# A change to a kernel

A Trainium2 kernel in Tile. Each change is traced through the code before it is run; then its result is given, and at the end why.

## The inputs

From the reference program:

~~~python
D_MODEL = 2048
BATCH = 1
SEQ = 256
DEPTH = 2
N_EVEN = (DEPTH + 1) // 2
N_ODD = DEPTH // 2
NORM_EPS = 1e-6
ATTN_GROUPS = ((128, 1), (512, 4), (2048, 16))
ATTN_HEADS_PER_GROUP = 8
ATTN_HEAD_DIM = 64
ATTN_BLOCK = 128
ATTN_GROUP_WIDTH = ATTN_HEADS_PER_GROUP * ATTN_HEAD_DIM
ATTN_QKV_WIDTH = 3 * len(ATTN_GROUPS) * ATTN_GROUP_WIDTH
ATTN_OUT_WIDTH = ATTN_GROUP_WIDTH
POOL_WINDOWS = (2, 4, 8, 16)
POOL_GROUP_WIDTH = D_MODEL // 16
POOL_WIDTH = len(POOL_WINDOWS) * POOL_GROUP_WIDTH
EVEN_IN_WIDTH = ATTN_QKV_WIDTH + POOL_WIDTH
EVEN_OUT_WIDTH = ATTN_OUT_WIDTH + POOL_WIDTH
SSM_EXPAND = 2
SSM_D_INNER = SSM_EXPAND * D_MODEL
SSM_HEAD_DIM = 64
SSM_HEADS = SSM_D_INNER // SSM_HEAD_DIM
SSM_GROUPS = 8
SSM_STATE = 128
SSM_CONV = 4
SSM_CHUNK = 128
SSM_CONV_DIM = SSM_D_INNER + 2 * SSM_GROUPS * SSM_STATE
SSM_IN_WIDTH = SSM_D_INNER + SSM_CONV_DIM + SSM_HEADS
FFN_HIDDEN = 4 * D_MODEL
kernel_name = "hybrid_dilated_attn_pool_ssd_adaln"
def setup_inputs(seed: int = 0) -> dict:
    key = jax.random.key(seed)
    ks = jax.random.split(key, 24)
    f32 = jnp.float32
    nrm = lambda k, shape, scale: jax.random.normal(k, shape, f32) * scale
    D = D_MODEL
    dt0 = jnp.exp(jax.random.uniform(ks[16], (N_ODD, SSM_HEADS), f32, minval=math.log(1e-3), maxval=math.log(1e-1)))
    return {
        "x": nrm(ks[0], (BATCH, SEQ, D), 1.0),
        "c": nrm(ks[1], (BATCH, D), 1.0),
        "ada_w": nrm(ks[2], (DEPTH, D, 6 * D), 0.5 * D ** -0.5),
        "ada_b": nrm(ks[3], (DEPTH, 6 * D), 0.02),
        "norm_mix": 1.0 + nrm(ks[4], (DEPTH, D), 0.02),
        "norm_ffn": 1.0 + nrm(ks[5], (DEPTH, D), 0.02),
        "ffn_w1": nrm(ks[6], (DEPTH, D, FFN_HIDDEN), D ** -0.5),
        "ffn_w2": nrm(ks[7], (DEPTH, FFN_HIDDEN, D), FFN_HIDDEN ** -0.5),
        "even_w_in": nrm(ks[8], (N_EVEN, D, EVEN_IN_WIDTH), D ** -0.5),
        "pool_w": nrm(ks[9], (N_EVEN, len(POOL_WINDOWS), POOL_GROUP_WIDTH, POOL_GROUP_WIDTH), POOL_GROUP_WIDTH ** -0.5),
        "pool_scale": 1.0 + nrm(ks[10], (N_EVEN, POOL_WIDTH), 0.02),
        "even_w_out": nrm(ks[11], (N_EVEN, EVEN_OUT_WIDTH, D), EVEN_OUT_WIDTH ** -0.5),
        "ssm_w_in": nrm(ks[12], (N_ODD, D, SSM_IN_WIDTH), D ** -0.5),
        "ssm_conv_w": nrm(ks[13], (N_ODD, SSM_CONV, SSM_CONV_DIM), SSM_CONV ** -0.5),
        "ssm_conv_b": nrm(ks[14], (N_ODD, SSM_CONV_DIM), 0.02),
        "ssm_dt_bias": dt0 + jnp.log(-jnp.expm1(-dt0)),
        "ssm_a_log": jnp.log(jax.random.uniform(ks[15], (N_ODD, SSM_HEADS), f32, minval=1.0, maxval=16.0)),
        "ssm_d": 1.0 + nrm(ks[17], (N_ODD, SSM_HEADS), 0.02),
        "ssm_norm": 1.0 + nrm(ks[18], (N_ODD, SSM_D_INNER), 0.02),
        "ssm_w_out": nrm(ks[19], (N_ODD, SSM_D_INNER, D), SSM_D_INNER ** -0.5),
        "final_norm": 1.0 + nrm(ks[20], (D,), 0.02),
    }
def setup_inputs(seed=0):
    import zlib
    import numpy as np
    out = dict(_drawn_inputs(seed))
    spreads = {}
    factors = {'norm_mix': 6.122,
     'norm_ffn': 4.403,
     'pool_scale': 8.0,
     'ssm_conv_b': 64.0,
     'ssm_d': 64.0,
     'ssm_norm': 64.0,
     'final_norm': 8.182}
    for name, (base, spread) in spreads.items():
        noise = np.random.default_rng([zlib.crc32(name.encode()), seed]).standard_normal(out[name].shape)
        drawn = base * np.exp(spread * noise) if base else spread * noise
        out[name] = __import__('jax').numpy.asarray(drawn.astype(out[name].dtype))
    for name, factor in factors.items():
        out[name] = (out[name] * factor).astype(out[name].dtype)
    return out
~~~

## The kernel

This version passes the check below. Parts that the changes do not touch are left out, as marked.

~~~python
from contextlib import ExitStack
import concourse.bass as bass
import concourse.tile as tile
from concourse import mybir
from concourse.masks import make_identity
from concourse._compat import with_exitstack
F32 = mybir.dt.float32
F32R = mybir.dt.float32r
AF = mybir.ActivationFunctionType
ALU = mybir.AluOpType
PSUM = bass.MemoryType.PSUM
DRAM = bass.MemoryType.DRAM
P = 128
T = 256
D = 2048
KT = D // P
EPS = 1e-6
GROUPS = 8
WINDOWS = (2, 4, 8, 16)
ALIGN, ROOM = 256, 16
MOVING, PAIR, THREE = (0, 0), (16, 0), (16, 16)
C_NMIX, C_NFFN, C_FIN, C_ADAB = 0, 32, 64, 80
C_PSCALE = C_ADAB + 192
C_CW = C_PSCALE + 4
C_CB = C_CW + 192
C_SNORM = C_CB + 48
C_DTB = C_SNORM + 32
C_ALOG = C_DTB + 1
C_SKIP = C_ALOG + 64
C_ALL = C_SKIP + 64
@with_exitstack
def trunk(ctx, tc, xin, cb, fin, adaT, par, m0, m1, tri_in, icnt, pw_in,
          wvq, wu, wqk, wo, sdt, sx, sz_in, swo, w1, w1w, w2, out):
    nc = tc.nc
    V, S, G, PE, SP = nc.vector, nc.scalar, nc.gpsimd, nc.tensor, nc.sync
    const = ctx.enter_context(tc.tile_pool(name="const", bufs=1))
    wp = ctx.enter_context(tc.tile_pool(name="weights", bufs=4))
    tp = ctx.enter_context(tc.tile_pool(name="temps", bufs=2))
    sp = ctx.enter_context(tc.tile_pool(name="small", bufs=4))
    accp = ctx.enter_context(tc.tile_pool(name="accp", bufs=5, space=PSUM))
    misc = ctx.enter_context(tc.tile_pool(name="miscp", bufs=3, space=PSUM))
    dram = ctx.enter_context(tc.tile_pool(name="scratch", bufs=1, space=DRAM))
    ones = const.tile([P, P], F32, name="ones")
    V.memset(ones, 1.0)
    x = [const.tile([P, D], F32, name=f"x{c}") for c in range(2)]
    cond = const.tile([P, D], F32, name="cond", tag="cond")
# ... lines 47 to 50 left out
    prm = const.tile([P, C_ALL], F32, name="prm")
# ... lines 52 to 54 left out
    tri = const.tile([P, P], F32, name="tri")
    SP.dma_start(tri, tri_in)
    ident = const.tile([P, P], F32, name="ident")
    make_identity(nc, ident)
    mhalf = const.tile([P, 2], F32, name="mhalf")
    V.memset(mhalf, -0.5)
    def xb(b, c):
        return x[c][:, b * 512:(b + 1) * 512]
    def pcol(c, n=1):
        return prm[:, c:c + n]
    SH1, SC1, G1, SH2, SC2, G2 = range(6)
    acc_ada = [const.tile([P, 96], F32, name=f"ada{l}") for l in range(2)]
    mod = [[const.tile([P, KT], F32, name=f"mod{l}_{i}") for i in range(6)] for l in range(2)]
    def ada_tile(l, i, kt):
        raw = wp.tile([P, D], F32, name="raw")
        SP.dma_start(raw, adaT[l, i * KT + kt])
        V.scalar_tensor_tensor(raw, raw, 1.0, cond, op0=ALU.mult, op1=ALU.mult,
                               accum_out=acc_ada[l][:, i * KT + kt:i * KT + kt + 1])
    def ada_finish(l, i, k0, n):
        src = acc_ada[l][:, i * KT + k0:i * KT + k0 + n]
        bias = pcol(C_ADAB + l * 96 + i * KT + k0, n)
        dst = mod[l][i][:, k0:k0 + n]
        if i in (SC1, SC2):
            tmp = sp.tile([P, 4], F32, name="adatmp")
            V.scalar_tensor_tensor(tmp[:, 0:n], src, 1.0, bias, op0=ALU.add, op1=ALU.add)
            V.tensor_tensor(dst, tmp[:, 0:n], pcol((C_NMIX if i == SC1 else C_NFFN) + l * KT + k0, n), op=ALU.mult)
        else:
            V.tensor_tensor(dst, src, bias, op=ALU.add)
    def ada_jobs(l, kinds, n=4):
        jobs = []
        for k0 in range(0, KT, n):
            for kt in range(k0, k0 + n):
                for i in kinds:
                    jobs.append((l, i, kt, n if kt == k0 + n - 1 else 0))
        return jobs
    def ada_run(job):
        l, i, kt, n = job
        ada_tile(l, i, kt)
        if n:
            ada_finish(l, i, kt + 1 - n, n)
            if i in (G1, G2) and kt == KT - 1:
                gate_row(l, i)
    gate, rows = [None], {}
    def gate_row(l, i):
        ps = misc.tile([P, 512], F32, name="mp")
        PE.transpose(ps[0:KT, 0:P], mod[l][i], ident)
        row = tp.tile([P, P], F32, name="grow", tag="corr", bufs=1)
        S.activation(row[0:KT], ps[0:KT, 0:P], AF.Copy)
        dr = dram.tile([KT, P], F32, name=f"g_dr{l}{i}")
        S.dma_start(dr, row[0:KT])
        rows[l, i] = dr
    def load_gate(l, i, tile):
        gate[0] = tile
        SP.dma_start(tile, rows[l, i].partition_broadcast(P))
    def gb(b, g=None):
        g = gate[0][:, b * 4:(b + 1) * 4, :] if g is None else g
        return g.rearrange("p k f -> p (k f)")
    class Feed:
        def __init__(self, jobs, slots, wait=0):
            self.jobs, self.rate = list(jobs), len(jobs) / slots
            self.credit = -wait * self.rate
        def tick(self):
            self.credit += self.rate
            while self.jobs and self.credit >= 1.0 - 1e-9:
                self.credit -= 1.0
                ada_run(self.jobs.pop(0))
        def drain(self, cond=lambda job: True):
            while self.jobs and cond(self.jobs[0]):
                ada_run(self.jobs.pop(0))
    feed = [Feed([], 1)]
    def load(ap, nk, width, off=MOVING):
        raw = wp.tile([P, D], F32, name="raw")
        SP.dma_start(raw[:, 0:nk * width], ap)
        half = nk // 2
        parts = [split(wp, raw[:, s * half * width:(s + 1) * half * width], half, off) for s in range(2)]
        feed[0].tick()
        return parts
    def split(pool, src, rows, off=MOVING):
        n = src.shape[1]
        hi, lo = (pool.tile([P, D // 2 + ROOM], F32R, name=name, align_bytes=ALIGN)[:, o:o + n] for name, o in zip(("hi", "lo"), off))
        S.activation(hi, src, AF.Copy)
        V.tensor_tensor(lo, src, hi.bitcast(F32), op=ALU.subtract)
        return hi.rearrange("p (k w) -> p k w", k=rows), lo.rearrange("p (k w) -> p k w", k=rows), rows
    class Stream:
        def __init__(self, aps, width):
            self.aps, self.width, self.halves, self.raw = aps, width, [], None
        def half(self, i):
            while len(self.halves) <= i:
                n = len(self.halves)
                ap, nk = self.aps[n // 2]
                if n % 2 == 0:
                    self.raw = wp.tile([P, D], F32, name="raw")
                    SP.dma_start(self.raw[:, 0:nk * self.width], ap)
                size = nk // 2 * self.width
                self.halves.append(split(wp, self.raw[:, (n % 2) * size:(n % 2 + 1) * size], nk // 2, PAIR))
                if n % 2:
                    feed[0].tick()
            return self.halves[i]
    def load_row(ap, pool):
        raw = pool.tile([P, D // 2], F32, name="rawh")
        SP.dma_start(raw, ap)
        return split(wp, raw, 1, THREE)
    def mm(acc, hi, lo, r, first, last, one=False, skip=False):
        if one:
            PE.matmul(acc, hi, r[:, 0:T], start=first, stop=False, skip_group_check=skip)
            PE.matmul(acc, hi, r[:, T:2 * T], start=False, stop=False, skip_group_check=skip)
            PE.matmul(acc, lo, r[:, 0:T], start=False, stop=last, skip_group_check=skip)
        else:
            PE.matmul(acc, hi, r, start=first, stop=False)
            PE.matmul(acc[:, T:2 * T], lo, r[:, 0:T], start=False, stop=last)
    def mm_chunk(acc, hi, lo, r, c, first):
        rh, rl = r[:, c * P:(c + 1) * P], r[:, T + c * P:T + (c + 1) * P]
        out = acc[:, c * P:(c + 1) * P]
        PE.matmul(out, hi, rh, start=first and c == 0, stop=False, skip_group_check=True)
        PE.matmul(out, hi, rl, start=False, stop=False, skip_group_check=True)
        PE.matmul(out, lo, rh, start=False, stop=False, skip_group_check=True)
    def opening(h, stream, nt, extra=None):
        acc = [accp.tile([P, 512], F32, name="acc") for _ in range(nt)]
        def tiles(kt):
            hi, lo, n = stream.half(kt // 2)
            for t in range(nt):
                ts = slice(t * P, (t + 1) * P)
                yield acc[t], hi[:, kt % 2, ts], lo[:, kt % 2, ts], h(kt)
        for kt in range(8):
            if kt == 2:
                h.piece_of(1, 0)
            if kt == 6:
                h.piece_of(0, 1)
            for a, hi, lo, r in tiles(kt):
                mm_chunk(a, hi, lo, r, 0, kt == 0)
        if extra:
            extra = extra()
        for kt in range(8):
            if kt == 1:
                h.piece_of(1, 1)
            if kt in (2, 4, 6):
                stream.half(3 + kt // 2)
            if kt in (2, 6):
                h.piece(2 + kt // 4)
            for a, hi, lo, r in tiles(kt):
                mm_chunk(a, hi, lo, r, 1, False)
            if extra:
                extra(kt)
        for kt in range(8, KT):
            for a, hi, lo, r in tiles(kt):
                PE.matmul(a, hi, r, start=False, stop=False, skip_group_check=True)
                PE.matmul(a[:, T:2 * T], lo, r[:, 0:T], start=False, stop=(kt == KT - 1), skip_group_check=True)
            if extra:
                extra(kt)
        return acc
    def gemm_ws(aps, rhs, width):
        nt = width // P
        acc = [accp.tile([P, 512], F32, name="acc") for _ in range(nt)]
        kt = 0
        total = sum(n for _, n in aps)
        for ap, nk in aps:
            for hi, lo, n in load(ap, nk, width, PAIR):
                for t, j in [(t, j) for t in range(nt) for j in range(n)]:
                    k = kt + j
# ... lines 214 to 216 left out
        return acc
    def xs_step(acc, a, hi, lo, first, last, cs=(0, 1)):
        for c in cs:
            ah, al = a[:, c * P:(c + 1) * P], a[:, T + c * P:T + (c + 1) * P]
            PE.matmul(acc[c], ah, hi, start=first, stop=False)
            PE.matmul(acc[c], ah, lo, start=False, stop=False)
            PE.matmul(acc[c], al, hi, start=False, stop=last)
    def gemm_xs(aps, lhs, width, done=None, nx=None):
        acc = [accp.tile([P, 512], F32, name="acc") for _ in range(2)]
        kt = 0
        total = sum(n for _, n in aps)
        for ap, nk in aps[:len(aps) - 2] if done else aps:
            for hi, lo, n in load(ap, nk, width):
                for j in range(n):
                    xs_step(acc, lhs(kt), hi[:, j, :], lo[:, j, :], kt == 0, kt == total - 1)
                    kt += 1
        if done:
            tail = [part for ap, nk in aps[len(aps) - 2:] for part in load(ap, nk, width)]
            for c in range(2):
                for k in range(8):
                    if c:
                        nx.beside(k)
                    hi, lo, n = tail[k // 2]
                    xs_step(acc, lhs(kt + k), hi[:, k % 2, :], lo[:, k % 2, :], kt + k == 0, k == 7, (c,))
                done(acc[c], c)
        return acc
    def chunks(ap, n=4):
        return [(ap[c], n) for c in range(ap.shape[0])]
    def evac(ps, dst):
        S.activation(dst, ps[:, 0:T], AF.Copy)
        V.tensor_tensor(dst, ps[:, T:2 * T], dst, op=ALU.add)
    ssq = [None, None]
    def add_square(b, c):
        if ssq[0] is None:
            ssq[0] = sp.tile([P, 8], F32, name="ssq")
        sq = tp.tile([P, 512], F32, name="sq", tag="gt", bufs=3)
        S.activation(sq, xb(b, c), AF.Square, accum_out=ssq[0][:, b * 2 + c:b * 2 + c + 1])
    def rms_base(n=3):
        t = sp.tile([P, 2], F32, name="sst")
        V.tensor_tensor(t, ssq[0][:, 0:2], ssq[0][:, 2:4], op=ALU.add)
        if n == 3:
            V.tensor_tensor(t, t, ssq[0][:, 4:6], op=ALU.add)
        ssq[1] = sp.tile([P, 2], F32, name="ssb")
        V.tensor_scalar(ssq[1], t, 1.0 / D, EPS, op0=ALU.mult, op1=ALU.add)
    def rms(c, n=3):
        ms = sp.tile([P, 1], F32, name="ms")
        base = ssq[1][:, c:c + 1]
        if n == 2:
            V.scalar_tensor_tensor(ms, ssq[0][:, 4 + c:5 + c], 1.0 / D, base, op0=ALU.mult, op1=ALU.add)
            base = ms
        V.scalar_tensor_tensor(ms, ssq[0][:, 6 + c:7 + c], 1.0 / D, base, op0=ALU.mult, op1=ALU.add)
        if c:
            ssq[0] = None
        r = sp.tile([P, 1], F32, name="rc")
        G.tensor_tensor(r, ms, mhalf[:, 0:1], op=ALU.pow)
        return r
    class Hidden:
        def __init__(self, l, a, b, stream=None, pool=None, base=3):
            self.l, self.a, self.b, self.stream, self.base = l, a, b, stream, base
            self.r, self.h, self.ready = [None, None], [None] * 4, None
            self.xr = pool.tile([P, KT, T], F32, name="xr", bufs=1) if pool else None
        def start(self, c):
            self.r[c] = rms(c, self.base)
        def beside(self, k):
            if self.xr is not None:
                if k == 7:
                    self.turn_out(0, 0)
            elif k in (2, 4):
                self.stream.half(k // 2 - 1)
            elif k == 7:
                self.piece_of(0, 0)
                self.ready = self.scaled(1, 0, True)
        def tile(self, i):
            if self.h[i] is None:
                self.h[i] = const.tile([P, 4, 2 * T], F32R, name=f"h{i}", tag=f"h{i}", align_bytes=ALIGN)
            return self.h[i]
        def scaled(self, i, c, on_act):
            xr = tp.tile([P, 512], F32, name="xr", tag="gt", bufs=3)
            if on_act:
                S.activation(xr, xb(i, c), AF.Copy, scale=self.r[c])
            else:
                V.tensor_scalar(xr, xb(i, c), self.r[c], None, op0=ALU.mult)
            return xr
        def turned(self, i):
            xr = [self.scaled(i, c, c == 1) for c in range(2)]
            out = []
            for j in range(2):
                ps = misc.tile([P, 512], F32, name="mp")
                for k in range(2):
                    for c in range(2):
                        PE.transpose(ps[:, k * T + c * P:k * T + (c + 1) * P],
                                     xr[c][:, (j * 2 + k) * P:(j * 2 + k + 1) * P], ident)
                out.append(ps)
            return out
        def turned_of(self, i, c, on_act=True):
            xr, self.ready = self.ready or self.scaled(i, c, on_act), None
            ps = misc.tile([P, 512], F32, name="mp")
            for k in range(4):
                PE.transpose(ps[:, k * P:(k + 1) * P], xr[:, k * P:(k + 1) * P], ident)
            return ps
        def turn_out(self, i, c):
            ps = self.turned_of(i, c, i % 2 == 0)
            dst = self.xr[:, i * 4:(i + 1) * 4, c * P:(c + 1) * P]
            src = ps.rearrange("p (k t) -> p k t", k=4)
            if i % 2:
                S.activation(dst, src, AF.Copy)
            else:
                self.turned_last = V.tensor_copy(dst, src)
        def affine(self, kt):
            return mod[self.l][self.a][:, kt:kt + 1], mod[self.l][self.b][:, kt:kt + 1]
        def make(self, kt, t, hf=None):
            hf = hf or tp.tile([P, T], F32, name="hf", tag="hf")
            hv = self(kt)
            sc, bi = self.affine(kt)
            S.activation(hv[:, 0:T], t, AF.Identity, bias=bi, scale=sc)
            S.activation(hf, t, AF.Identity, bias=bi, scale=sc)
            V.tensor_tensor(hv[:, T:2 * T], hf, hv[:, 0:T].bitcast(F32), op=ALU.subtract)
            return hf
        def piece(self, i):
            for j, ps in enumerate(self.turned(i)):
                for k in range(2):
                    kt = i * 4 + j * 2 + k
                    self.modulate(kt, ps[:, k * T:(k + 1) * T], 0, T)
        def piece_of(self, i, c):
            ps = self.turned_of(i, c)
            for k in range(4):
                self.modulate(i * 4 + k, ps[:, k * P:(k + 1) * P], c * P, P)
        def modulate(self, kt, src, t0, n):
            hf = tp.tile([P, T], F32, name="hf", tag="hf")[:, 0:n]
            hv = self(kt)
            sc, bi = self.affine(kt)
            hi, lo = hv[:, t0:t0 + n], hv[:, T + t0:T + t0 + n]
            V.tensor_scalar(hf, src, sc, bi, op0=ALU.mult, op1=ALU.add)
            S.activation(hi, hf, AF.Copy)
            V.tensor_tensor(lo, hf, hi.bitcast(F32), op=ALU.subtract)
        def __call__(self, kt):
            return self.tile(kt // 4)[:, kt % 4, :]
    def gated(ps, b, c, g=None):
        t = tp.tile([P, 512], F32, name="gt", tag="gt", bufs=3)
        V.tensor_tensor(t, ps, gb(b, g), op=ALU.mult)
        V.tensor_tensor(xb(b, c), xb(b, c), t, op=ALU.add)
    class Ending:
        def load(self):
            self.frow = const.tile([P, D], F32, name="cond", tag="cond")
            SP.dma_start(self.frow, fin.partition_broadcast(P))
        def weigh(self, b, c):
            V.tensor_tensor(xb(b, c), xb(b, c), self.frow[:, b * 512:(b + 1) * 512], op=ALU.mult)
        def beside(self, k):
            pass
        def start(self, c):
            r = rms(c)
            for b in (3, 0, 1, 2):
                o = self.out[c][:, b * 512:(b + 1) * 512]
                if b == 3:
                    V.scalar_tensor_tensor(o, xb(b, c), r, self.frow[:, b * 512:(b + 1) * 512], op0=ALU.mult, op1=ALU.mult)
                elif b == 2:
                    V.tensor_scalar(o, xb(b, c), r, None, op0=ALU.mult)
                else:
                    S.activation(o, xb(b, c), AF.Copy, scale=r)
                SP.dma_start(out[c, :, b * 512:(b + 1) * 512], o)
    def up_wide(h, jobs):
        for i in range(1, 4):
            h.turn_out(i, 0)
        for i in range(4):
            h.turn_out(i, 1)
        with tc.tile_pool(name="sweep1", bufs=4) as fp:
            acc = [accp.tile([P, 512], F32, name="acc") for _ in range(5)] + [misc.tile([P, 512], F32, name="mp") for _ in range(3)]
            for kt in range(KT):
                for half in range(2):
                    if half == 0:
                        h.make(kt, h.xr[:, kt, :])
                    elif jobs:
                        with tc.issue_after(h.turned_last.ins):
                            ada_run(jobs.pop(0))
                    hi, lo, _ = load_row(w1w[kt, :, half * 1024:(half + 1) * 1024], fp)
                    for j in range(8):
                        n = half * 8 + j
                        ts = slice(j * P, (j + 1) * P)
                        mm(acc[n // 2][:, (n % 2) * T:(n % 2 + 1) * T], hi[:, 0, ts], lo[:, 0, ts], h(kt),
                           kt == 0 and n % 2 == 0, kt == KT - 1, True, True)
        return acc
    def mlp(l, h, nx, wide=()):
        wacc = up_wide(h, list(wide)) if wide else None
        if wide:
            h.pools.close()
        with tc.tile_pool(name=f"mlp{l}", bufs=2) as mp:
            ym = [mp.tile([P, D], F32, name=f"ym{c}", bufs=1) for c in range(2)]
            hid = {}
            def new_hid(q, b):
                hid[q, b] = mp.tile([P, 4, 2 * T], F32R, name="hid", bufs=5, align_bytes=ALIGN)
                return hid[q, b]
            def new_z():
                return mp.tile([P, T], F32, name="z", bufs=3)
            def squared_relu(src, z, ht, t):
                hi, lo = ht[:, t, 0:T], ht[:, t, T:2 * T]
                S.activation(z, src, AF.Relu)
                S.activation(hi, z, AF.Square)
                S.activation(z, z, AF.Square)
                V.tensor_tensor(lo, z, hi.bitcast(F32), op=ALU.subtract)
            def up(q, b, first=False):
                acc = opening(h, h.stream, 4) if first else gemm_ws(chunks(w1[l, q * 4 + b]), h, 512)
                ht = new_hid(q, b)
                for t in range(4):
                    z = new_z()
                    evac(acc[t], z)
                    squared_relu(z, z, ht, t)
            def down(q, b):
                def done(acc, c):
                    gated(acc, b, c)
                    add_square(b, c)
                    if b == 3:
                        nx.start(c)
                    elif isinstance(nx, Ending):
                        nx.weigh(b, c)
                aps, lhs = chunks(w2[l, q, b]), lambda k: hid[q, k // 4][:, k % 4, :]
                if q == 3 and b == 3:
                    feed[0].drain()
                    rms_base()
                    gemm_xs(aps, lhs, 512, done, nx)
                    return
                acc = gemm_xs(aps, lhs, 512)
                for c in range(2):
# ... lines 439 to 441 left out
                    elif q < 3:
                        V.tensor_tensor(yv, acc[c], yv, op=ALU.add)
                        if q == 2:
                            V.tensor_tensor(yv, yv, gb(b), op=ALU.mult)
                            V.tensor_tensor(xb(b, c), xb(b, c), yv, op=ALU.add)
                    else:
                        done(acc[c], c)
            if wide:
# ... lines 450 to 453 left out
                up(1, 0)
            else:
                for b in range(4):
                    up(0, b, first=(b == 0))
            for q in range(4):
                if q == 3 and isinstance(nx, Ending):
                    nx.load()
                    nx.out = ym
                if q == 1:
                    feed[0].drain(lambda job: job[0] == l)
                    load_gate(l, G2, mp.tile([P, KT, P], F32, name="gate", bufs=1))
                for b in range(4):
                    down(q, b)
                if q < 3:
                    for b in range(1 if wide and q == 0 else 0, 4):
                        up(q + 1, b)
    @with_exitstack
    def mixer0(ctx0, jobs2, following):
        maskp = ctx0.enter_context(tc.tile_pool(name="maskp", bufs=1, side="right"))
        mask0 = maskp.tile([P, 384], F32, name="mask0")
        mask1 = maskp.tile([P, 768], F32, name="mask1")
        inv = maskp.tile([P, 4, 16], F32, name="inv")
        pw = maskp.tile([P, 4, P], F32, name="pw")
        with tc.tile_pool(name="sweep0", bufs=4) as fp:
# ... lines 478 to 483 left out
            vacc = [[(accp.tile([P, 512], F32, name="acc") if g * 2 + c < 5 else misc.tile([P, 512], F32, name="mp"))
                     for c in range(2)] for g in range(3)]
            qacc = [misc.tile([P, 512], F32, name="mp") for _ in range(2)]
            jobs = ada_jobs(0, (SC1, SH1), 1)
            full = {}
            def half_row(kt, half):
                raw = fp.tile([P, D // 2], F32, name="rawh")
# ... lines 491 to 496 left out
                for blk in (half * 2, half * 2 + 1):
# ... lines 498 to 501 left out
                    if blk < 3:
                        for c in range(2):
                            ah, al = r[:, c * P:(c + 1) * P], r[:, T + c * P:T + (c + 1) * P]
                            PE.matmul(vacc[blk][c], ah, bh, start=(kt == 0), stop=False)
                            PE.matmul(vacc[blk][c], ah, bl, start=False, stop=False)
                            PE.matmul(vacc[blk][c], al, bh, start=False, stop=(kt == KT - 1))
                    else:
                        for t in range(4):
                            ts = slice(t * P, (t + 1) * P)
                            mm(qacc[t // 2][:, (t % 2) * T:(t % 2 + 1) * T], bh[:, ts], bl[:, ts], r,
                               kt == 0 and t % 2 == 0, kt == KT - 1, True, True)
            for kt in range(KT):
                ada_run(jobs.pop(0))
# ... lines 515 to 520 left out
        with tc.tile_pool(name="mix0", bufs=2) as mp:
# ... lines 522 to 525 left out
            catp = ctx0.enter_context(tc.tile_pool(name="catp", bufs=1, side="right"))
            cat_a = catp.tile([P, 4, 2 * T], F32R, name="cat_a", align_bytes=ALIGN)
            cat_p = catp.tile([P, 4, 2 * T], F32R, name="cat_p", align_bytes=ALIGN)
            wins = [mp.tile([P, 16 + T], F32, name=f"win{i}", bufs=1) for i in range(4)]
# ... lines 530 to 532 left out
            for g in range(3):
                row = []
                for c in range(2):
                    v = mp.tile([P, 512], F32, name=f"v{g}{c}", bufs=1)
# ... lines 537 to 539 left out
            def head(pr, par, qk):
                hd = 2 * pr + par
                sl = slice(par * 64, par * 64 + 64)
                s0 = mp.tile([P, 384], F32, name="s0")
                s1 = mp.tile([P, 768], F32, name="s1")
                mx = mp.tile([P, 4], F32, name="mx")
                nb = mp.tile([P, 2], F32, name="nb")
                den = mp.tile([P, 2], F32, name="den")
                rden = mp.tile([P, 2], F32, name="rden")
                ps = misc.tile([P, 512], F32, name="mp")
                for g in range(3):
                    PE.matmul(ps[:, g * P:(g + 1) * P], qk[g][0][sl, 0:P], qk[g][1][sl, 0:P], start=True, stop=True)
                V.tensor_tensor_reduce(s0, ps[:, 0:384], mask0, scale=1.0, scalar=-3e38, op0=ALU.add, op1=ALU.max, accum_out=mx[:, 0:1])
                ps = misc.tile([P, 512], F32, name="mp")
                for g in range(2):
                    PE.matmul(ps[:, g * T:(g + 1) * T], qk[g][0][sl, P:T], qk[g][1][sl, :], start=True, stop=True)
                V.tensor_tensor_reduce(s1[:, 0:512], ps, mask1[:, 0:512], scale=1.0, scalar=-3e38, op0=ALU.add, op1=ALU.max, accum_out=mx[:, 1:2])
                ps = misc.tile([P, 512], F32, name="mp")
                PE.matmul(ps[:, 0:T], qk[2][0][sl, P:T], qk[2][1][sl, :], start=True, stop=True)
                V.tensor_tensor_reduce(s1[:, 512:768], ps[:, 0:T], mask1[:, 512:768], scale=1.0, scalar=-3e38, op0=ALU.add, op1=ALU.max, accum_out=mx[:, 2:3])
                V.tensor_scalar(nb[:, 0:1], mx[:, 0:1], -0.125, None, op0=ALU.mult)
                V.tensor_scalar(nb[:, 1:2], mx[:, 1:2], mx[:, 2:3], -0.125, op0=ALU.max, op1=ALU.mult)
# ... lines 562 to 566 left out
                pt = mp.tile([P, 9 * P], F32, name="pt")
# ... lines 568 to 573 left out
                for i0, i1 in ((0, 4), (4, 8), (8, 9)):
                    ps = misc.tile([P, 512], F32, name="mp")
                    for i in range(i0, i1):
                        PE.transpose(ps[:, (i - i0) * P:(i - i0 + 1) * P], src[i], ident)
                    w = (i1 - i0) * P
                    S.activation(pt[:, i0 * P:i1 * P], ps[:, 0:w], AF.Copy)
                o = misc.tile([P, 512], F32, name="mp")
                hs = slice(hd * 64, hd * 64 + 64)
                for g in range(3):
                    PE.matmul(o[sl, 0:T], vt[g][0][:, hs], pt[:, g * T:(g + 1) * T], start=(g == 0), stop=False)
                    PE.matmul(o[sl, P:T], vt[g][1][:, hs], pt[:, (6 + g) * P:(7 + g) * P], start=False, stop=(g == 2))
                S.activation(cat_a[sl, pr, 0:T], o[sl, 0:T], AF.Copy)
                V.tensor_tensor(cat_a[sl, pr, T:2 * T], o[sl, 0:T], cat_a[sl, pr, 0:T].bitcast(F32), op=ALU.subtract)
            feed[0] = Feed(jobs2, 31)
            tiles = []
            for b in range(6):
                if b:
                    acc = gemm_ws(chunks(wqk[b - 1]), h, 512)
                else:
                    acc = [qacc[t // 2][:, (t % 2) * T:(t % 2 + 1) * T] for t in range(4)]
                for t in range(4):
                    q = mp.tile([P, T], F32, name="qk", bufs=9)
                    if b:
                        evac(acc[t], q)
                    else:
                        S.activation(q, acc[t], AF.Copy)
                    tiles.append(q)
# ... lines 601 to 606 left out
            for gi in range(4):
# ... lines 608 to 610 left out
                for j in range(gi + 1):
                    n = wins[2 + j % 2]
                    V.tensor_tensor(n[:, 16:], s[:, 16:], s[:, 16 - (1 << j):16 + T - (1 << j)], op=ALU.add)
                    s = n
                d = mp.tile([P, T], F32, name="dif", bufs=1)
                V.scalar_tensor_tensor(d, s[:, 16:], 1.0 / WINDOWS[gi], u[:, 16:], op0=ALU.mult, op1=ALU.subtract)
                f = mp.tile([P, 16], F32, name="fix")
                V.tensor_tensor(f, s[:, 16:32], inv[:, gi, :], op=ALU.mult)
                V.tensor_tensor(d[:, 0:16], f, u[:, 16:32], op=ALU.subtract)
                ps = misc.tile([P, 512], F32, name="mp")
                PE.matmul(ps[:, 0:T], pw[:, gi, :], d, start=True, stop=True)
                scol = pcol(C_PSCALE + gi)
                S.activation(cat_p[:, gi, 0:T], ps[:, 0:T], AF.Copy, scale=scol)
                V.scalar_tensor_tensor(cat_p[:, gi, T:2 * T], ps[:, 0:T], scol, cat_p[:, gi, 0:T].bitcast(F32),
                                       op0=ALU.mult, op1=ALU.subtract)
        nx = following()
        for b0 in (0, 2):
            acc = [[accp.tile([P, 512], F32, name="acc") for _ in range(2)] for _ in range(2)]
            if b0 == 0:
                load_gate(0, G1, const.tile([P, KT, P], F32, name="gate", tag="h3", align_bytes=ALIGN))
            for i, cat in enumerate((cat_a, cat_p)):
                parts = []
                for b in (b0, b0 + 1):
                    parts.append(load(wo[b, i], 4, 512))
                if i and b0:
                    feed[0].drain()
                    rms_base(2)
                for cs in ((0,), (1,)) if i and b0 else ((0, 1),):
                    for b in (b0, b0 + 1):
                        for k in range(4):
                            if cs == (1,):
                                nx.beside((b - b0) * 4 + k)
                            hi, lo, n = parts[b - b0][k // 2]
                            xs_step(acc[b - b0], cat[:, k, :], hi[:, k % 2, :], lo[:, k % 2, :],
                                    i == 0 and k == 0, i == 1 and k == 3, cs)
                        if i:
                            for c in cs:
                                gated(acc[b - b0][c], b, c)
                                add_square(b, c)
                    if i and b0:
                        nx.start(cs[0])
        return nx
    pair = [0]
    def mixer1(h, nx):
        with tc.tile_pool(name="mix1", bufs=2) as mp:
            acc, first = dt_and_first(h, mp)
            H = 64
            def t64(name, tag, bufs):
                return mp.tile([P, T], F32, name=name, tag=tag, bufs=bufs)[0:H]
            v, s, s2, po = (t64(n, "bc", 4) for n in ("dt_v", "dt_s", "dt_s2", "dt_po"))
            av, e, aT = (t64(n, "xs", 5) for n in ("dt_av", "dt_e", "aT"))
            corr = tp.tile([P, T], F32, name="corr", bufs=1)
            S.activation(corr[0:H], acc[0:H, T:2 * T], AF.Copy)
            V.scalar_tensor_tensor(v, acc[0:H, 0:T], prm[0:H, C_DTB:C_DTB + 1], corr[0:H], op0=ALU.add, op1=ALU.add)
            S.activation(av, v, AF.Abs)
            S.activation(e, av, AF.Exp, scale=-1.0)
            V.tensor_scalar(s2, e, 2.0, None, op0=ALU.add)
            V.reciprocal(s, s2)
            V.tensor_tensor(s, s, e, op=ALU.mult)
            V.tensor_tensor(s2, s, s, op=ALU.mult)
            V.tensor_scalar(po, s2, 1.0 / 19.0, None, op0=ALU.mult)
            for n in (17, 15, 13, 11, 9, 7, 5, 3):
                V.scalar_tensor_tensor(po, po, 1.0 / n, s2, op0=ALU.add, op1=ALU.mult)
            V.scalar_tensor_tensor(po, po, 1.0, s, op0=ALU.add, op1=ALU.mult)
            S.activation(v, v, AF.Relu)
            V.scalar_tensor_tensor(v, po, 2.0, v, op0=ALU.mult, op1=ALU.add)
            ea = mp.tile([P, H], F32, name="ea", bufs=1)
            S.activation(ea, pcol(C_ALOG, H), AF.Exp)
            dtok, atok = [], []
            wend = mp.tile([P, H], F32, name="wend", bufs=1)
            expa = mp.tile([P, H], F32, name="expa", bufs=1)
            for c in range(2):
                ps = misc.tile([P, 512], F32, name="mp")
                PE.transpose(ps[:, 0:H], v[:, c * P:(c + 1) * P], ident[0:H, 0:H])
                dk = mp.tile([P, H], F32, name=f"dtok{c}", bufs=1)
                S.activation(dk, ps[:, 0:H], AF.Copy)
                da = mp.tile([P, H], F32, name="da", bufs=1)
                V.scalar_tensor_tensor(da, dk, -1.0, ea, op0=ALU.mult, op1=ALU.mult)
                ps = misc.tile([P, 512], F32, name="mp")
                PE.matmul(ps[:, 0:H], tri, da, start=True, stop=True)
                PE.matmul(ps[0:H, P:2 * P], da, tri, start=True, stop=True)
                if c == 0:
                    PE.matmul(ps[:, 2 * P:2 * P + H], ones, da, start=True, stop=True)
                ak = mp.tile([P, H], F32, name=f"atok{c}", bufs=1)
                S.activation(ak, ps[:, 0:H], AF.Copy)
                S.activation(aT[:, c * P:(c + 1) * P], ps[0:H, P:2 * P], AF.Copy)
                if c == 0:
                    V.tensor_tensor(wend, ps[:, 2 * P:2 * P + H], ak, op=ALU.subtract)
                    S.activation(wend, wend, AF.Exp)
                    V.tensor_tensor(wend, wend, dk, op=ALU.mult)
                else:
                    S.activation(expa, ak, AF.Exp)
                dtok.append(dk)
                atok.append(ak)
            a_dr = dram.tile([H, T], F32, name="a_dr")
            S.dma_start(a_dr, aT)
            def conv_silu(ps, ch, dst):
                xp = mp.tile([P, 3 + T], F32, name="xp")
                G.memset(xp[:, 0:3], 0.0)
                evac(ps, xp[:, 3:])
                cv = mp.tile([P, T], F32, name="cv")
                S.activation(cv, xp[:, 0:T], AF.Identity, bias=pcol(C_CB + ch), scale=pcol(C_CW + ch))
                for j in range(1, 4):
                    V.scalar_tensor_tensor(cv, xp[:, j:j + T], pcol(C_CW + j * 48 + ch), cv, op0=ALU.mult, op1=ALU.add)
                S.activation(dst, cv, AF.Silu)
            def b8(ap):
                return ap.unsqueeze(2).to_broadcast([P, 8, 64])
            def v8(ap):
                return ap.rearrange("p (h e) -> p h e", h=8)
            yn = {}
            def group(g):
                bt = mp.tile([P, T], F32, name="bc", tag="bc", bufs=4)
                ct = mp.tile([P, T], F32, name="bc", tag="bc", bufs=4)
                xs = [mp.tile([P, T], F32, name="xs", tag="xs", bufs=5) for _ in range(4)]
                hs = slice(g * 8, g * 8 + 8)
                em = []
                for c in range(2):
                    a = mp.tile([P, 8, P], F32, name="em", bufs=3)
# ... lines 729 to 737 left out
                ps = misc.tile([P, 512], F32, name="mp")
                for c in range(2):
                    PE.matmul(ps[:, c * P:(c + 1) * P], bt[:, c * P:(c + 1) * P], ct[:, c * P:(c + 1) * P], start=True, stop=True)
                cbm = mp.tile([P, 2, P], F32, name="cbm", bufs=1)
# ... lines 742 to 744 left out
                ps = misc.tile([P, 512], F32, name="mp")
                PE.transpose(ps[:, 0:P], bt[:, 0:P], ident)
                btok = mp.tile([P, P], F32, name="btok", bufs=1)
# ... lines 748 to 752 left out
                xe = mp.tile([P, 512], F32, name="xe", tag="xe", bufs=3)
                for c in range(2):
                    ps = misc.tile([P, 512], F32, name="mp")
                    for t in range(4):
                        PE.transpose(ps[:, t * P:(t + 1) * P], xs[t][:, c * P:(c + 1) * P], ident)
                    a = mp.tile([P, 512], F32, name="xdt")
# ... lines 759 to 761 left out
                    d = mp.tile([P, 512], F32, name="xd")
# ... lines 763 to 765 left out
                ps = misc.tile([P, 512], F32, name="mp")
                PE.matmul(ps, btok, xe, start=True, stop=True)
                hin = mp.tile([P, 512], F32, name="hin", tag="xe", bufs=3)
                S.activation(hin, ps, AF.Copy)
                yd = xd
                for c in range(2):
                    ps = misc.tile([P, 512], F32, name="mp")
# ... lines 773 to 775 left out
                ps = misc.tile([P, 512], F32, name="mp")
                PE.matmul(ps, ct[:, P:T], hin, start=True, stop=True)
                yo = mp.tile([P, 512], F32, name="yo", tag="xe", bufs=3)
                V.tensor_tensor(v8(yo), v8(ps), b8(expa[:, hs]), op=ALU.mult)
                V.tensor_tensor(yd[1], yd[1], yo, op=ALU.add)
                acc = gemm_xs(chunks(sz_in[g]), h, 512)
                if g == GROUPS - 1:
                    ynt = const.tile([P, 4, 2 * T], F32R, name="h3", tag="h3", align_bytes=ALIGN)
                else:
                    ynt = mp.tile([P, 4, 2 * T], F32R, name="yn", bufs=3, align_bytes=ALIGN)
                yn[g] = ynt
                ss = sp.tile([P, 2], F32, name="ss")
                for c in range(2):
                    sz = mp.tile([P, 512], F32, name="sz", tag="xe", bufs=3)
# ... lines 790 to 792 left out
                ms = sp.tile([P, 2], F32, name="ms")
                V.tensor_scalar(ms, ss, 1.0 / 512, EPS, op0=ALU.mult, op1=ALU.add)
                r = sp.tile([P, 2], F32, name="r")
                G.tensor_tensor(r, ms, mhalf, op=ALU.pow)
                for c in range(2):
                    S.activation(yd[c], yd[c], AF.Copy, scale=r[:, c:c + 1])
                for t in range(4):
                    ps = misc.tile([P, 512], F32, name="mp")
# ... lines 801 to 805 left out
            def w_out(j):
                for b in range(4):
                    if j == 3 and b == 3:
                        rms_base()
                    last = j == 3 and b == 3
                    def block_gate():
                        gt = mp.tile([P, 4, P], F32, name="gate", bufs=1)
                        SP.dma_start(gt, rows[1, G1][b * 4:(b + 1) * 4, :].partition_broadcast(P))
                        return gt
                    def done(acc, c):
                        gated(acc, b, c, gt)
                        if j == 3:
                            add_square(b, c)
                        if last:
                            nx.start(c)
                    aps, lhs = [(swo[j, b, i], 4) for i in range(2)], lambda k: yn[2 * j + k // 4][:, k % 4, :]
                    if last:
                        feed[0].drain()
                        gt = block_gate()
                        gemm_xs(aps, lhs, 512, done, nx)
                    else:
                        acc = gemm_xs(aps, lhs, 512)
                        gt = block_gate()
                        for c in range(2):
                            done(acc[c], c)
            for step in (0, 1, 2, "o0", 3, 4, "o1", 5, 6, 7, "o2", "o3"):
                if isinstance(step, int):
                    group(step)
                else:
                    w_out(int(step[1]))
    def dt_and_first(h, pool):
        def dt():
            raw = wp.tile([P, D], F32, name="raw")[:, 0:KT * 64]
            SP.dma_start(raw, sdt)
            dh, dl = (pool.tile([P, KT * 64], F32R, name=n, tag="em", bufs=3) for n in ("dh", "dl"))
            S.activation(dh, raw, AF.Copy)
            V.tensor_tensor(dl, raw, dh.bitcast(F32), op=ALU.subtract)
            acc = accp.tile([P, 512], F32, name="acc")
            box.append(acc)
            def step(kt):
                r, ks = h(kt), slice(kt * 64, (kt + 1) * 64)
                PE.matmul(acc[0:64], dh[:, ks], r, start=(kt == 0), stop=False)
                PE.matmul(acc[0:64, T:2 * T], dl[:, ks], r[:, 0:T], start=False, stop=(kt == KT - 1))
            return step
        box = []
        first = opening(h, h.stream, 3, dt)
        return box[0], first
    for b in range(4):
        for c in range(2):
            add_square(b, c)
    rms_base()
    jobs = ada_jobs(0, (SC2, SH2), 1)
    early = 20
    feed[0] = Feed([], 1)
    def wide_input():
        pools = ExitStack()
        h = Hidden(0, SC2, SH2, pool=pools.enter_context(tc.tile_pool(name="turn", bufs=1)), base=2)
        h.pools = pools
        return h
    h = mixer0(ada_jobs(0, (G1,)) + jobs[:early], wide_input)
    feed[0] = Feed(ada_jobs(0, (G2,)) + ada_jobs(1, (SC1, SH1)) + ada_jobs(1, (G1,)), 104)
    nx = Hidden(1, SC1, SH1, stream=Stream(chunks(sx[0, 0]), 384))
    mlp(0, h, nx, jobs[early:])
    feed[0] = Feed(ada_jobs(1, (SC2, SH2)), 90)
    h, nx = nx, Hidden(1, SC2, SH2, stream=Stream(chunks(w1[1, 0]), 512))
    mixer1(h, nx)
    feed[0] = Feed(ada_jobs(1, (G2,)), 40)
    mlp(1, nx, Ending())
def layout(inputs):
    import numpy as np
    a = {k: np.asarray(v) for k, v in inputs.items()}
    f32 = np.float32
    def cols(v):
        v = v.reshape(-1)
        return v.reshape(-1, P).T
    def blocks(w, order=None, width=512, nk=4):
        if order is not None:
            w = w[:, order]
        k, n = w.shape
        w = w.reshape(k // (P * nk), nk, P, n // width, width)
        return np.ascontiguousarray(w.transpose(3, 0, 2, 1, 4)).reshape(n // width, k // (P * nk), P, nk * width)
# ... lines 887 to 931 left out
    r["w1"] = np.stack([blocks(m) for m in a["ffn_w1"]])
    r["w1w"] = np.ascontiguousarray(a["ffn_w1"][0][:, 0:D]).reshape(KT, P, D)
    r["w2"] = np.stack([np.stack([blocks(m) for m in l.reshape(4, D, D)]) for l in a["ffn_w2"]])
    return r
_INS = ["xin", "cb", "fin", "adaT", "par", "m0", "m1", "tri", "icnt", "pw", "wvq", "wu", "wqk", "wo", "sdt", "sx", "sz", "swo", "w1", "w1w", "w2"]
def kernel(**inputs):
# ... lines 938 to 940 left out
    ins = layout(inputs)
    nc = bacc.Bacc("TRN2", target_bir_lowering=False, num_devices=1)
    arrays, args = {}, []
    for name in _INS:
        arr = np.ascontiguousarray(ins[name])
        arrays[f"in_{name}_dram"] = arr
        args.append(nc.dram_tensor(f"in_{name}_dram", arr.shape, mybir.dt.from_np(arr.dtype), kind="ExternalInput").ap())
    out = nc.dram_tensor("out_0_dram", (2, P, D), F32, kind="ExternalOutput").ap()
# ... lines 949 to 954 left out
~~~

## The check

Each version is built for the chip and then run in the instruction-level simulator with its race detector on. The run must end, and the outputs must be finite and agree with the reference within bounds. A version can fail by a data race, a semaphore race, a deadlock, NaN or inf, wrong values, a read of memory that it has not written, or a refusal by the build. The simulator fills memory that was never written with NaN and refuses most reads of bytes that still belong to an earlier tile. Tile gives a tile its slot at its first write; tiles of one tag take their slots in the order in which the code first writes them, while other ready work may be reordered; a deadlock over slots is found when the kernel is built. The race detector takes semaphore waits and drains, with what follows from them, as order. Queue order serves between TensorE's matmuls and transposes, except in the row-tile case below; on another engine it does not order a compute instruction's write after an earlier compute instruction's read, whatever the distance. It also counts as data races, when nothing orders them, two engines on one PSUM bank and 32-partition quadrant, reads included; two matmuls from different row tiles of one tiling mode into one bank and quadrant; and two Pool instructions in which different Q7 cores both read or both write the same 16 partitions, the cores being counted from each operand's start partition. A wait on an engine's compute instruction covers its earlier compute instructions. Most reads of SBUF or PSUM bytes last written under another tensor's name are refused, padding included.

## Change 1, to the kernel above

~~~diff
--- before.py
+++ after.py
@@ -1,4 +1,4 @@
-from contextlib import ExitStack
+from contextlib import ExitStack, nullcontext
 import concourse.bass as bass
 import concourse.tile as tile
 from concourse import mybir
@@ -163,11 +163,10 @@
             PE.matmul(acc, hi, r, start=first, stop=False)
             PE.matmul(acc[:, T:2 * T], lo, r[:, 0:T], start=False, stop=last)
     def mm_chunk(acc, hi, lo, r, c, first):
-        rh, rl = r[:, c * P:(c + 1) * P], r[:, T + c * P:T + (c + 1) * P]
-        out = acc[:, c * P:(c + 1) * P]
-        PE.matmul(out, hi, rh, start=first and c == 0, stop=False, skip_group_check=True)
-        PE.matmul(out, hi, rl, start=False, stop=False, skip_group_check=True)
-        PE.matmul(out, lo, rh, start=False, stop=False, skip_group_check=True)
+        def part(ap):
+            return ap.rearrange("p (s c t) -> p s c t", s=2, c=2)[:, :, c, :]
+        PE.matmul(part(acc), hi, part(r), start=first and c == 0, stop=False, skip_group_check=True)
+        PE.matmul(acc[:, T + c * P:T + (c + 1) * P], lo, r[:, c * P:(c + 1) * P], start=False, stop=False, skip_group_check=True)
     def opening(h, stream, nt, extra=None):
         acc = [accp.tile([P, 512], F32, name="acc") for _ in range(nt)]
         def tiles(kt):
@@ -354,7 +353,7 @@
     def gated(ps, b, c, g=None):
         t = tp.tile([P, 512], F32, name="gt", tag="gt", bufs=3)
         V.tensor_tensor(t, ps, gb(b, g), op=ALU.mult)
-        V.tensor_tensor(xb(b, c), xb(b, c), t, op=ALU.add)
+        return V.tensor_tensor(xb(b, c), xb(b, c), t, op=ALU.add)
     class Ending:
         def load(self):
             self.frow = const.tile([P, D], F32, name="cond", tag="cond")
@@ -377,18 +376,21 @@
     def up_wide(h, jobs):
         for i in range(1, 4):
             h.turn_out(i, 0)
-        for i in range(4):
-            h.turn_out(i, 1)
+        h.turn_out(0, 1)
         with tc.tile_pool(name="sweep1", bufs=4) as fp:
             acc = [accp.tile([P, 512], F32, name="acc") for _ in range(5)] + [misc.tile([P, 512], F32, name="mp") for _ in range(3)]
             for kt in range(KT):
                 for half in range(2):
+                    last = h.last_gate if 0 < 2 * kt + half < 4 else h.turned_last
                     if half == 0:
                         h.make(kt, h.xr[:, kt, :])
+                        if kt in (0, 2, 4):
+                            h.turn_out(1 + kt // 2, 1)
                     elif jobs:
                         with tc.issue_after(h.turned_last.ins):
                             ada_run(jobs.pop(0))
-                    hi, lo, _ = load_row(w1w[kt, :, half * 1024:(half + 1) * 1024], fp)
+                    with tc.issue_after(last.ins) if kt + half else nullcontext():
+                        hi, lo, _ = load_row(w1w[kt, :, half * 1024:(half + 1) * 1024], fp)
                     for j in range(8):
                         n = half * 8 + j
                         ts = slice(j * P, (j + 1) * P)
@@ -584,7 +586,7 @@
                     PE.matmul(o[sl, P:T], vt[g][1][:, hs], pt[:, (6 + g) * P:(7 + g) * P], start=False, stop=(g == 2))
                 S.activation(cat_a[sl, pr, 0:T], o[sl, 0:T], AF.Copy)
                 V.tensor_tensor(cat_a[sl, pr, T:2 * T], o[sl, 0:T], cat_a[sl, pr, 0:T].bitcast(F32), op=ALU.subtract)
-            feed[0] = Feed(jobs2, 31)
+            feed[0] = Feed(jobs2, 29)
             tiles = []
             for b in range(6):
                 if b:
@@ -645,7 +647,7 @@
                                     i == 0 and k == 0, i == 1 and k == 3, cs)
                         if i:
                             for c in cs:
-                                gated(acc[b - b0][c], b, c)
+                                nx.last_gate = gated(acc[b - b0][c], b, c)
                                 add_square(b, c)
                     if i and b0:
                         nx.start(cs[0])
@@ -855,7 +857,7 @@
             add_square(b, c)
     rms_base()
     jobs = ada_jobs(0, (SC2, SH2), 1)
-    early = 20
+    early = 18
     feed[0] = Feed([], 1)
     def wide_input():
         pools = ExitStack()
~~~

### Trace

1. The diff, hunk by hunk.
 - Import: `nullcontext` joins `ExitStack`.
 - `mm_chunk`: three matmuls become two. The first writes a strided `[P, 2, 128]` output in the `acc` bank (columns c*128.. and 256+c*128..); the second adds `lo` times the high part at columns 256+c*128.
 - `gated`: returns its last VectorE instruction.
 - `up_wide`: of the `h.turn_out(i, 1)` calls, only `h.turn_out(0, 1)` stays ahead of the sweep. `turn_out(1, 1)`, `(2, 1)` and `(3, 1)` move to kt = 0, 2, 4 inside it. Each takes one tile of tag `mp` from `misc`. `load_row` goes under `issue_after`.
 - `mixer0`: `Feed(jobs2, 29)`, and `nx.last_gate` is stored.
 - `early` goes from 20 to 18.

2. `mm_chunk`, layout. Are the strided operands legal and is the output inside one bank? `acc` is `[P, 512]` fp32, 2 KiB, and `"p (s c t) -> p s c t"` with s=2, c=2 gives t=128. Fixing c leaves step 256, count 2, then step 1, count 128: 256 columns of one bank, with partitions from dim 0. `part(r)` has the same shape over `h(kt)`: r columns c*128 (high) and 256+c*128 (low). Both fit the rule in the Trainium skill's PSUM page that one matmul output stays within one bank.

3. `mm_chunk`, accumulation. At kt=0, c=0 the first matmul has `start=True`; the skill's PSUM page says this clears the bits over the whole 2 KiB bank and quadrants written, then writes 0..127 and 256..383. The `lo` matmul then adds to 256..383. For c=1 `start` is false and columns 128..255 and 384..511 still have clear bits, so the first write overwrites. From kt=8, `PE.matmul(a, hi, r, ...)` adds to all 512 columns. The sum of the halves is hi*rh + hi*rl + lo*rh, as `evac` adds `ps[:, T:2 * T]`. Formerly the low products sat in the first half; the sum is equal. The dt accumulator is a separate tile.

4. `early = 18`. Are modulation values traced before `make` reads them? `ada_jobs(0, (SC2, SH2), 1)` has 32 jobs, two per kt. Eighteen run earlier, 14 remain. Before `make(kt)` in the sweep, kt jobs have been popped, so 18 + kt must be at least 2*(kt+1), or kt at most 16. At kt=15 all 32 have run, since 14 pops end at kt=13. Closed by the count. `jobs2` is 16 + 18 = 34 jobs at 29 slots; the 20 loads of the five `wqk` blocks advance about 23 jobs, past the 16 of G1, so `rows[0, G1]` exists at `load_gate`, and the loads of `wu` and `wo` take the rest before `feed[0].drain()`.

5. `last_gate` and `turned_last`. Are both attributes set before their reads? `nx.last_gate = gated(...)` runs in `mixer0` on the same `Hidden` that reaches `up_wide` as `h`. `turned_last` is set by `turn_out(0, 0)` in `beside(7)`, and later by `(2, 0)` and `(0, 1)`. The value `last` is read before the new `turn_out` of that trip, so each edge points at an instruction already traced. At kt=0, half=0, `nullcontext` is taken. These edges point backwards in program order and make no cycle by themselves.

6. `up_wide`, the `misc` slots. `misc` has `bufs=3`, and each `mp` tile is one bank. `accp` holds five. The sweep takes `acc` as five `accp` tiles and `[misc.tile(...) for _ in range(3)]`, all eight banks. Is a bank left for the turns now inside the sweep?
 - Trip kt=0, half=0: the matmuls use n = 0..7, so `acc[0]`..`acc[3]`, all `accp`. `turn_out(1, 1)` traces `ps = misc.tile(...)` and its transposes before any `misc` accumulator is written. Slots follow first writes, so this tile gets a slot and is freed after its copy into `xr`.
 - Trip kt=0, half=1: n = 8..15, `acc[4]`..`acc[7]`. `acc[5]`, `acc[6]` and `acc[7]` are first written here and fill all three `misc` slots.

7. Trip kt=2, half=0: `turn_out(1 + 2 // 2, 1)` is `turn_out(2, 1)`. Its first transpose needs a fourth `mp` tile. Can any of the three be released by then? `acc[5]`..`acc[7]` are written again at every kt up to `kt == KT - 1`, returned by `return acc`, and read only after that, in `mlp`, in lines left out. Their release follows those reads, so it comes after the kt=15 matmuls.

8. Can the kt=15 matmuls run without the waiting turn? `make(kt, h.xr[:, kt, :])` at kt=8..11 reads all 256 tokens of `xr[:, 8:12]`, whose columns 128..255 are written by `turn_out(2, 1)`. The matmuls at kt=8 read `h(kt)` produced there, and kt=15 needs `xr[:, 12:16]` from `turn_out(3, 1)`, also waiting for a `misc` slot. So the slot waits for the accumulators' release, the release waits for kt=15, and kt=15 waits for the turn.

9. Could reordering break the cycle? Hoisting `turn_out(2, 1)` before kt=0, half=1 would put its first write ahead of `acc[5]`'s, but tiles of one tag are first written in code order. The earlier version made every turn before any `misc` accumulator was written, so it had no such cycle. No spare bank exists in `accp`, a different pool, either.

10. Weighing. The `mm_chunk` rewrite, the job counts and the issue edges close. The forecast rests on `turn_out(2, 1)` at kt=2: three `mp` slots held by accumulators that cannot finish without it, on every schedule. A slot deadlock found when the kernel is built is expected, before any run.

Verdict before the run: it deadlocks (chance of passing: 4 in 100).

### Result

The version deadlocked.

~~~text
DeadlockException: Deadlock detected!
Tile mp_3348 (needed by I-3349, InstMatmult from kernel.py::314) is waiting for a slot of tag 'mp' (without tag= or offset=, a tile's tag is its name) of pool 'miscp' (bufs=3); all of that tag's slots are held by mp_3192, mp_3193, mp_3194.
Tile cond_21050 (needed by I-21051, InstDMACopy from kernel.py::360) is waiting for a slot of tag 'cond' (without tag= or offset=, a tile's tag is its name) of pool 'const' (bufs=1); all of that tag's slots are held by cond_79.
Tile rawh_3537 (needed by I-3538, InstDMACopy from kernel.py::155) is waiting for a slot of tag 'rawh' (without tag= or offset=, a tile's tag is its name) of pool 'sweep1' (bufs=4); all of that tag's slots are held by rawh_3390, rawh_3424, rawh_3458, rawh_3501.
Tile raw_3669 (needed by I-3670, InstDMACopy from kernel.py::70) is waiting for a slot of tag 'raw' (without tag= or offset=, a tile's tag is its name) of pool 'weights' (bufs=4); all of that tag's slots are held by raw_3384, raw_3454, raw_3531, raw_3601.
If the tiles on a line above must be live at the same time, raise bufs= for their tag or give some of them another tag.
  line 951, in kernel: with tile.TileContext(nc) as tc:
~~~

## Trying a fix

Step 7 names the fault and step 8 closes its cycle. The first message line is that turn: `mp_3348`, needed by I-3349 at kernel.py::314, is the `ps` of `turn_out(2, 1)` at kt=2. The holders `mp_3192`, `mp_3193`, `mp_3194` are `acc[5]` to `acc[7]`, filling `miscp` (bufs=3).

~~~diff
--- before.py
+++ after.py
@@ -385,6 +385,7 @@
                     if half == 0:
                         h.make(kt, h.xr[:, kt, :])
-                        if kt in (0, 2, 4):
-                            h.turn_out(1 + kt // 2, 1)
+                        if kt == 0:
+                            for i in range(1, 4):
+                                h.turn_out(i, 1)
                     elif jobs:
                         with tc.issue_after(h.turned_last.ins):
~~~

All three late turns now first write their `mp` tiles in trip kt=0, half=0, whose matmuls touch only `acc[0]` to `acc[3]` in `accp`. Each tile is freed by its copy into `xr`, so `acc[5]` to `acc[7]` can then take the three slots. `make(0)` still precedes these turns, and every issue edge points backwards. The remaining risk is a fault that the build stop hid, in the strided matmuls or the order of `load_row`; both recount cleanly. Chance of passing: 88 in 100.

The patched version passed the check.

The run confirms that the patched version builds and passes the simulator's check; it was not run on a chip. The patch cures the fault: the three turns in question finish with their `mp` tiles before `acc[5]` to `acc[7]` need the slots. It gives up the spread of `turn_out(2, 1)` and `turn_out(3, 1)` over kt=2 and kt=4. The strided `mm_chunk`, the counts and the issue edges passed together, so none is proven alone.

## Why change 1 failed

Tiles of one tag take their slots in the order of first writes, and a slot comes back only after the last use of its tile. When the holders fill every slot of the tag, a later tile that they need before their own last use therefore waits for ever. The order of first writes comes from the check as stated. Before the change, `up_wide` traced every `h.turn_out(i, 1)` ahead of the sweep, so all turns used `misc` before the sweep's accumulators filled it.

On a chip. The build stops while the instructions are being ordered, so no program exists and nothing reaches a chip.

The trace in hindsight. Steps 6 to 8 decided it, and they hold. Recounts agree: 18 early jobs leave 14, popped at kt=0..13; 34 jobs over 29 slots give 23 after 20 loads.

The patched version keeps the `mm_chunk` rewrite, `early = 18`, the 29 slots and the `last_gate` edges, and it passed, so it bears out steps 2 to 5 together for the simulator. The release in step 7 touches left-out lines of `mlp`, but the printed kt=15 matmuls already hold the slots. The trace named no second fault, and the run showed none.

To carry over. When work that takes a pool tile is moved into a loop whose accumulators fill that same tag, find the first trip that writes the accumulators and check whether any later request must finish before they can be released.
